# A change to a kernel

A Trainium2 kernel in Tile for eight cores. Each change is traced through the code before it is run; then its result is given, and at the end why.

## The inputs

From the reference program:

~~~python
D_MODEL = 2048
BATCH = 1
SEQ = 256
DEPTH = 1
CHUNK = 64
EPS = 1e-6
NEG_INF = -1e30
D_MIX = D_MODEL
DIFF_WIDTH = D_MIX // 2
GMLP_WIDTH = D_MIX - DIFF_WIDTH
DIFF_HEADS = 8
DIFF_QK_DIM = DIFF_WIDTH // DIFF_HEADS // 2
DIFF_V_DIM = 2 * DIFF_QK_DIM
ROPE_DIMS = DIFF_QK_DIM // 4
ROPE_THETA = 500000.0
Q_BLOCK = 128
GMLP_GROUPS = 8
GMLP_GROUP_CH = GMLP_WIDTH // GMLP_GROUPS
GMLP_LEN = 128
Q_COLS = DIFF_HEADS * 2 * DIFF_QK_DIM
K_COLS = DIFF_HEADS * 2 * DIFF_QK_DIM
V_COLS = DIFF_HEADS * DIFF_V_DIM
U_COLS = GMLP_WIDTH
Z_COLS = GMLP_WIDTH
IN_COLS = Q_COLS + K_COLS + V_COLS + U_COLS + Z_COLS
PEER_HEADS = 8
PEER_N_KEYS = 128
PEER_N_EXPERTS = PEER_N_KEYS * PEER_N_KEYS
PEER_QUERY_DIM = 256
PEER_HALF = PEER_QUERY_DIM // 2
PEER_TOPK = 16
PEER_TOKEN_BLOCK = 128
kernel_name = "hymba_diffattn_gmlp_peer_block"
_drawn_inputs = setup_float32
def setup_float32(seed: int = 0) -> dict:
    key = jax.random.key(0)
    ks = jax.random.split(key, 20)
    f32 = jnp.float32
    nrm = lambda k, shape, s: jax.random.normal(k, shape, f32) * s
    gain = lambda k, shape: 1.0 + 0.02 * jax.random.normal(k, shape, f32)
    return {
        "x": jax.random.normal(ks[0], (BATCH, SEQ, D_MODEL), f32),
        "mix_norm_g": gain(ks[1], (DEPTH, D_MODEL)),
        "w_in": nrm(ks[2], (DEPTH, D_MODEL, IN_COLS), D_MODEL ** -0.5),
        "lambda_q1": nrm(ks[3], (DEPTH, DIFF_QK_DIM), 0.1),
        "lambda_k1": nrm(ks[4], (DEPTH, DIFF_QK_DIM), 0.1),
        "lambda_q2": nrm(ks[5], (DEPTH, DIFF_QK_DIM), 0.1),
        "lambda_k2": nrm(ks[6], (DEPTH, DIFF_QK_DIM), 0.1),
        "subln_g": gain(ks[7], (DEPTH, DIFF_V_DIM)),
        "gmlp_z_norm_g": gain(ks[8], (DEPTH, GMLP_WIDTH)),
        "gmlp_w_s": nrm(ks[9], (DEPTH, GMLP_GROUPS, GMLP_LEN, GMLP_LEN), GMLP_LEN ** -0.5),
        "gmlp_b_s": gain(ks[10], (DEPTH, GMLP_GROUPS, GMLP_LEN)),
        "gmlp_out_g": gain(ks[11], (DEPTH, GMLP_WIDTH)),
        "w_out": nrm(ks[12], (DEPTH, D_MIX, D_MODEL), D_MIX ** -0.5),
        "ffn_norm_g": gain(ks[13], (DEPTH, D_MODEL)),
        "peer_w_q": nrm(ks[14], (DEPTH, D_MODEL, PEER_HEADS * PEER_QUERY_DIM), D_MODEL ** -0.5),
        "peer_sub_keys": nrm(ks[15], (DEPTH, PEER_HEADS, 2, PEER_N_KEYS, PEER_HALF), PEER_HALF ** -0.5),
        "peer_u": nrm(ks[16], (DEPTH, PEER_N_EXPERTS, D_MODEL), D_MODEL ** -0.5),
        "peer_v": nrm(ks[17], (DEPTH, PEER_N_EXPERTS, D_MODEL), 0.3),
        "final_norm_g": gain(ks[18], (D_MODEL,)),
    }
def setup_float32(seed=0):
    import zlib
    import numpy as np
    out = dict(_drawn_inputs(seed))
    spreads = {}
    factors = {'lambda_q1': 3.294,
     'lambda_q2': 64.0,
     'subln_g': 12.623,
     'gmlp_z_norm_g': 21.557,
     'gmlp_b_s': 18.962,
     'gmlp_out_g': 10.647,
     'ffn_norm_g': 11.407,
     'final_norm_g': 8.046}
    for name, (base, spread) in spreads.items():
        noise = np.random.default_rng([zlib.crc32(name.encode()), seed]).standard_normal(out[name].shape)
        drawn = base * np.exp(spread * noise) if base else spread * noise
        out[name] = __import__('jax').numpy.asarray(drawn.astype(out[name].dtype))
    for name, factor in factors.items():
        out[name] = (out[name] * factor).astype(out[name].dtype)
    return out
def setup_inputs():
    return {k: jnp.asarray(v).astype(jnp.bfloat16) for k, v in setup_float32(0).items()}
~~~

## The kernel

This version passes the check below. Parts that the changes do not touch are left out, as marked.

~~~python
import math
from contextlib import ExitStack
import numpy as np
import concourse.bass as bass
import concourse.tile as tile
from concourse import mybir
from concourse.masks import make_identity
FP32 = mybir.dt.float32
BF16 = mybir.dt.bfloat16
U32 = mybir.dt.uint32
I32 = mybir.dt.int32
ALU = mybir.AluOpType
ACTF = mybir.ActivationFunctionType
AX = mybir.AxisListType
P = 128
S = 256
D = 2048
KD = D // P
NT = S // P
NE = 16
EPS = 1e-6
NEG = -1e30
ALL = ("core_a", "core_b", "hbm")
GROUPS = [list(range(8))]
# ... lines 25 to 37 left out
def _rope_table():
    pos = np.arange(S, dtype=np.float32)
    inv = np.float32(500000.0) ** (-np.arange(0, 16, 2, dtype=np.float32) / np.float32(16))
    ang = pos[:, None] * inv[None, :]
    c, s = np.cos(ang), np.sin(ang)
    tab = np.concatenate([c, c, -s, s], axis=1).astype(np.float32)
    return np.ascontiguousarray(tab.reshape(NT, P, 32).transpose(1, 0, 2))
def kernel(tc, ins, outs):
    nc = tc.nc
    out = outs[0]
    V, A, G, T = nc.vector, nc.scalar, nc.gpsimd, nc.tensor
    sy = nc.sync
    pid = nc.partition_id()
    with ExitStack() as ctx:
# ... lines 52 to 54 left out
        def mm_tile():
            return psmm.tile([P, 512], FP32, name="mm", tag="mm")
        def tr_tile():
            return pstr.tile([P, 1024], BF16, name="tr", tag="tr")
        oA = perm.tile([P, 8, 256], BF16, name="oA")
        oB = perm.tile([P, 8, 256], BF16, name="oB")
        ost = perm.tile([P, 8, 2], FP32, name="ost")
        xA = perm.tile([P, 8, 256], BF16, name="xA")
        xB = perm.tile([P, 8, 256], BF16, name="xB")
        xst = perm.tile([P, 8, 2], FP32, name="xst")
        xres = perm.tile([P, 2, 256], FP32, name="xres")
        sel = [perm.tile([P, 3, 16], FP32, name=f"sel{h}") for h in range(2)]
        Grecv = [perm.tile([P, 8, 256], BF16, name=f"Grecv{h}") for h in range(2)]
        rs = [perm.tile([P, 8, 256], BF16, name=f"rs{h}") for h in range(2)]
        rsl = [perm.tile([P, n], BF16, name=f"rsl{j}") for j, n in enumerate((512, 256, 256))]
        out_all = [perm.tile([P, 8, 256], BF16, name=f"out_all{h}") for h in range(2)]
# ... lines 71 to 77 left out
        nsem = [0]
        def exchange(dst, src, **kw):
            s = cc.sems[nsem[0]]
            nsem[0] += 1
            inc = cc.remote_dma_broadcast_einops(dst, src, remote_sem=s, **kw)
            cc.wait_inc(s, inc, acquire=[dst])
        ET = mybir.EngineType
# ... lines 85 to 87 left out
        mid = mid_cm.__enter__()
        def ring_tile(shape):
            return ring.tile(shape, BF16, name="ring", tag="ring")
        ident = perm.tile([P, P], BF16, name="ident")
        make_identity(nc, ident[:])
        identf = perm.tile([P, P], FP32, name="identf")
        V.tensor_copy(identf[:], ident[:])
        onesb = perm.tile([P, P], BF16, name="onesb")
        V.memset(onesb[:], 1.0)
        onesr = perm.tile([1, P], FP32, name="onesr")
        V.memset(onesr[:], 1.0)
        def busy(n):
            pz = mm_tile()
            for _ in range(n):
                T.matmul(pz[:], lhsT=onesb[:], rhs=onesb[:].rearrange("p (o c) -> p o c", o=1).to_broadcast([P, 4, P]), start=True, stop=True)
        mhalf = perm.tile([P, 4], FP32, name="mhalf")
        V.memset(mhalf[:], -0.5)
        ebase = perm.tile([P, 16], FP32, name="ebase")
        V.memset(ebase[:], math.e)
        mrow = perm.tile([1, P], BF16, name="mrow")
        V.memset(mrow[:], 0.0)
        V.memset(mrow[:, 0:64], 1.0)
        mcol = perm.tile([1, NT, S], BF16, name="mcol")
        V.memset(mcol[:], 0.0)
        for tt in range(NT):
            V.memset(mcol[:, tt, tt * P + 64:tt * P + 128], NEG)
        iota_b = perm.tile([P, P], BF16, name="iota_b")
        G.iota(iota_b[:], [[1, P]], base=0, channel_multiplier=0, allow_small_or_imprecise_dtypes=True)
        iota16 = perm.tile([P, 16], BF16, name="iota16")
        G.iota(iota16[:], [[1, 16]], base=0, channel_multiplier=0, allow_small_or_imprecise_dtypes=True)
        pmi = mid.tile([P, P], I32, name="pmi")
        G.iota(pmi[:], [[1, P]], base=P, channel_multiplier=-1)
        V.tensor_scalar(pmi[:], pmi[:], 15, None, ALU.bitwise_and)
        pid_blk = perm.tile([P, P], FP32, name="pid_blk")
        V.tensor_scalar(pid_blk[:], pmi[:], 0, None, ALU.is_equal)
        selm = perm.tile([P, 4, P], BF16, name="selm")
# ... lines 124 to 128 left out
        prm = perm.tile([18, P], BF16, name="prm")
        A.dma_start(out=prm[0:16, :], in_=ins["mix_norm_g"][0].rearrange("(k p) -> k p", p=P))
        A.dma_start(out=prm[16:17, :], in_=ins["subln_g"][0:1, :])
        A.dma_start(out=prm[17:18, :], in_=ins["gmlp_out_g"][0:1, :])
# ... lines 133 to 135 left out
        warm = perm.tile([P, 1], FP32, name="warm")
        A.activation(warm[:], mhalf[:, 0:1], ACTF.Exp)
        lamv = perm.tile([1, 4, 64], BF16, name="lamv")
        for i, n in enumerate(("lambda_q1", "lambda_k1", "lambda_q2", "lambda_k2")):
            G.dma_start(out=lamv[:, i, :], in_=ins[n][0:1, :])
        rope = perm.tile([P, NT, 32], FP32, name="rope")
# ... lines 142 to 149 left out
        wsg = perm.tile([P, P], BF16, name="wsg")
        sy.dma_start(out=rope[:], in_=rope_d[:, :, :])
        gz = perm.tile([P, P], BF16, name="gz")
        bsb = perm.tile([P, P], BF16, name="bsb")
        for i, f in enumerate((2, 4, 3)):
            for kq in range(4):
                if (i, kq) == (2, 2):
                    sy.dma_start(out=wsg[:], in_=ins["gmlp_w_s"][0, 0])
                    sy.dma_start(out=gz[:], in_=ins["gmlp_z_norm_g"][0:1, :].to_broadcast([P, P]))
                    sy.dma_start(out=bsb[:], in_=ins["gmlp_b_s"][0, 0:1, :].to_broadcast([P, P]))
                sy.dma_start(out=w_vzu[i][:, kq * 4:kq * 4 + 4, :], in_=wsrc[:, kq * 4:kq * 4 + 4, f, bass.ds(pid * P, P)])
        w_u = w_vzu[2]
        ffngb = perm.tile([P, 2], BF16, name="ffngb")
        G.dma_start(out=ffngb[:], in_=ins["ffn_norm_g"][0].rearrange("(p m) -> p m", m=2))
        xown = mid.tile([P, NT, 256], BF16, name="xown")
        def hold(d, gate):
            tc.add_manual_dep(d.ins, gate.ins.name,
                              mybir.DependencyInfo(mybir.DependencyClass.Sync, mybir.DependencyReason.DATA), reason="hold")
        def load_w(src):
            halves = []
            for hh in range(2):
                t = ring.tile([P, 8, 256], BF16, name="ring", tag="ring")
                sy.dma_start(out=t[:], in_=src.rearrange("(k p) c -> p k c", p=P)[:, hh * 8:(hh + 1) * 8, :])
                halves.append(t)
            return halves
        def load_wq(src, gate):
            halves = []
            for hh in range(2):
                t = ring.tile([P, 8, 256], BF16, name="ring", tag="ring")
                d = sy.dma_start(out=t[:], in_=src.rearrange("(p c) n -> p c n", c=KD)[:, hh * 8:(hh + 1) * 8, :])
                if hh == 0:
                    hold(d, gate)
                halves.append(t)
            return halves
        PE_TILES = (0, 1, 2, 6, 10)
        usrc = ins["peer_u"][0].rearrange("(e p) d -> e p d", p=P)
        ublk = ins["peer_u"][0].rearrange("(e b j) (a d) -> e a j b d", b=4, j=32, a=4)
        vsrc = ins["peer_v"][0].rearrange("(e p) d -> e p d", p=P)
        def ring_load(src, e):
            t = ring.tile([P, D], BF16, name="ring", tag="ring")
            return t, sy.dma_start(out=t[:], in_=src[e])
        def rstd_of(pool, ss, n, name):
            k = ss.shape[-1]
            ms = pool.tile([P, k], FP32, name=name + "_ms")
            V.tensor_scalar(ms[:], ss, 1.0 / n, EPS, ALU.mult, ALU.add)
            r = pool.tile([P, k], FP32, name=name + "_r")
            G.tensor_tensor(r[:], ms[:], mhalf[:, 0:k], ALU.pow)
            return r
        def free_bcast(pool, r, name):
            pb = mm_tile()
            for tt in range(NT):
                T.matmul(pb[:, tt * P:(tt + 1) * P], lhsT=r[:, tt:tt + 1].to_broadcast([P, P]), rhs=identf[:],
                         start=True, stop=True)
            if name is None:
                return pb
            rb = pool.tile([P, S], FP32, name=name)
            A.copy(rb[:], pb[:, 0:S])
            return rb
        u_t = []
        UT = {}
        v_t = []
        def load_u(n, gate=None):
            for _ in range(n):
                if len(u_t) < NE:
                    e = len(u_t)
                    if e in PE_TILES:
                        t, d = ring_load(usrc, e)
                    else:
                        t = ring.tile([P, 4, 512], BF16, name="ring", tag="ring")
                        d = [sy.dma_start(out=t[32 * a:32 * (a + 1)], in_=ublk[e, a]) for a in range(4)][0]
                    u_t.append(t)
                    if gate is not None:
                        hold(d, gate)
                        gate = None
        halves = [0]
        def ut_half(eng=None):
            i, hh = divmod(halves[0], 2)
            if i >= len(PE_TILES):
                return
            e = PE_TILES[i]
            if hh == 0:
                UT[e] = ring.tile([P, KD, P], BF16, name="ring", tag="ring")
            if hh and eng is None:
                pt = psmm.tile([P, 1024], BF16, name="mm", tag="mm")
            else:
                pt = tr_tile()
            for j in range(8):
                kk = hh * 8 + j
                T.transpose(pt[:, j * P:(j + 1) * P],
                            u_t[e][:].rearrange("p (i c) -> p c i", c=KD)[:, kk], ident[:])
            dst = UT[e][:, hh * 8:(hh + 1) * 8, :]
            if hh or eng is not None:
                A.copy(dst, pt[:].rearrange("p (a b) -> p a b", b=P))
            else:
                V.tensor_copy(dst, pt[:].rearrange("p (a b) -> p a b", b=P))
            halves[0] += 1
        dve_tiles = [e for e in range(NE) if e not in PE_TILES]
        def ut_dve(parts=(0, 2)):
            e = dve_tiles[0]
            if parts[0] == 0:
                UT[e] = ring.tile([P, KD, P], BF16, name="ring", tag="ring")
            if parts[-1] == 2:
                dve_tiles.pop(0)
            for b in parts:
                V.transpose(UT[e][:, :, 32 * b:32 * (b + 2)].rearrange("p c (b j) -> p b c j", b=2),
                            u_t[e][:, b:b + 2, :].rearrange("p b (i c) -> p b c i", c=KD))
        def ut_trans(n, act_only=False):
            for _ in range(2 * n):
                ut_half(A if act_only else None)
        keys = perm.tile([P, 2, P], BF16, name="keys")
        w_out = load_w(ins["w_out"][0])
        sy.dma_start(out=xown[:], in_=x2d.rearrange("(t p) d -> p t d", p=P)[:, :, bass.ds(pid * 256, 256)])
        load_u(1)
        busy(6)
        ptp = tr_tile()
        T.transpose(ptp[:, 0:18], prm[0:18, :], ident[0:18, 0:18])
        prmT = perm.tile([P, 18], FP32, name="prmT")
# ... lines 267 to 269 left out
        ffngf = perm.tile([P, 2], FP32, name="ffngf")
        G.tensor_copy(ffngf[:], ffngb[:])
        subgf = perm.tile([P, 1], FP32, name="subgf")
        V.tensor_scalar(subgf[:], prmT[:, 16:17], 0.8, None, ALU.mult)
        ssxp = perm.tile([P, 2, NT], FP32, name="ssxp")
        ssx = perm.tile([P, NT], FP32, name="ssx")
        def ssq(E, tt, o):
            junk = mid.tile([P, 1024], BF16, name="junk", tag=f"junk{E is A}")
            src = xt[tt][:, o * 1024:(o + 1) * 1024]
            if E is A:
                A.activation(junk[:], src, ACTF.Square, accum_out=ssxp[:, o, tt:tt + 1])
            else:
                E.scalar_tensor_tensor(junk[:], src, 1.0, src, ALU.mult, ALU.mult, accum_out=ssxp[:, o, tt:tt + 1])
        xT = [ring_tile([P, 8, S]) for _ in range(2)]
        for o in range(2):
            for tt in range(NT):
                pt = tr_tile() if o == 0 else psmm.tile([P, 1024], BF16, name="mm", tag="mm")
# ... lines 287 to 292 left out
                for j in range(na):
                    A.activation(xT[o][:, j, tt * P:(tt + 1) * P], pt[:, j * P:(j + 1) * P], ACTF.Copy,
                                 scale=mixgf[:, 8 + j:9 + j])
                V.tensor_tensor(xT[o][:, na:8, tt * P:(tt + 1) * P],
                                pt[:, na * P:1024].rearrange("p (k t) -> p k t", k=8 - na),
                                mixgf[:, o * 8 + na:(o + 1) * 8].rearrange("p (k o) -> p k o", o=1).to_broadcast([P, 8 - na, P]),
                                ALU.mult)
        ssq(A, 0, 1)
        ssq(V, 1, 1)
        V.tensor_add(ssx[:], ssxp[:, 0, :], ssxp[:, 1, :])
        ps = [mm_tile() for _ in range(2)]
        for m in range(2):
            T.matmul(ps[m][:], lhsT=mrow[:], rhs=mcol[:], start=True, stop=False)
        rx = rstd_of(perm, ssx[:], D, "rx")
        ljunk = mid.tile([1, 2, 64], FP32, name="ljunk")
        lsum = mid.tile([1, 2], FP32, name="lsum")
        for i in range(2):
            V.scalar_tensor_tensor(ljunk[:, i, :], lamv[:, 2 * i, :], 1.0, lamv[:, 2 * i + 1, :], ALU.mult, ALU.mult,
                                   accum_out=lsum[:, i:i + 1])
        lexp = mid.tile([1, 2], FP32, name="lexp")
        A.activation(lexp[:], lsum[:], ACTF.Exp)
        nlam1 = mid.tile([1, 1], FP32, name="nlam1")
        V.scalar_tensor_tensor(nlam1[:], lexp[:, 1:2], -(0.8 - 0.6 * math.exp(0.0)), lexp[:, 0:1], ALU.add, ALU.subtract)
        pj = [mm_tile() for _ in range(NT)]
        wsT = mid.tile([P, P], BF16, name="wsT")
        keysT = perm.tile([P, 2, P], BF16, name="keysT")
        for kk in range(KD):
            for tt in range(NT):
                T.matmul(pj[tt][:, 0:256], lhsT=xT[kk // 8][:, kk % 8, tt * P:(tt + 1) * P], rhs=w_qk[kk // 8][:, kk % 8],
                         start=kk == 0, stop=kk == KD - 1)
        pvz = {}
        def vz_proj(i, g):
            w = w_vzu[i]
            if g == 0:
                pvz[i] = [mm_tile() for _ in range(NT)]
            for kk in range(g * 4, g * 4 + 4):
                for tt in range(NT):
                    T.matmul(pvz[i][tt][:, 0:P], lhsT=xT[kk // 8][:, kk % 8, tt * P:(tt + 1) * P], rhs=w[:, kk, :],
                             start=kk == 0, stop=kk == KD - 1)
        qk = mid.tile([P, NT, 4, 64], BF16, name="qk")
        cx = mid.tile([P, NT, 32], FP32, name="cx")
        v_sb = mid.tile([P, NT, P], BF16, name="v_sb")
        for tt in range(NT):
            pjv = pj[tt][:, 0:256].rearrange("p (a b) -> p a b", a=4)
            A.activation(qk[:, tt, :, 16:64], pjv[:, :, 16:64], ACTF.Copy, scale=rx[:, tt:tt + 1])
        ta = mid.tile([P, NT, 4, 16], FP32, name="ta")
        tb = mid.tile([P, NT, 4, 16], FP32, name="tb")
        for tt in range(NT):
            V.tensor_scalar(cx[:, tt], rope[:, tt], rx[:, tt:tt + 1], None, ALU.mult)
        def rt(tt, a, b):
            return cx[:, tt, a:b].rearrange("p (o c) -> p o c", o=1).to_broadcast([P, 4, b - a])
        for tt in range(NT):
            pjv = pj[tt][:, 0:256].rearrange("p (a b) -> p a b", a=4)
# ... lines 346 to 349 left out
        pl = tr_tile()[:, 0:2].bitcast(FP32)
        T.matmul(pl, lhsT=onesr[:], rhs=nlam1[:], start=True, stop=True)
        nlam = mid.tile([P, 1], FP32, name="nlam")
        busy(3)
# ... lines 354 to 357 left out
        qkT = mid.tile([P, 2, S], BF16, name="qkT")
        V.tensor_copy(qkT[:], pt[:, 0:512].rearrange("p (a b) -> p a b", a=2))
        for tt in range(NT):
            nk = (tt + 1) * P
            for m in range(2):
                T.matmul(ps[m][:, tt * S:tt * S + nk], lhsT=qkT[m * 64:(m + 1) * 64, 0, tt * P:(tt + 1) * P],
                         rhs=qkT[m * 64:(m + 1) * 64, 1, 0:nk], start=False, stop=tt == 1)
        for g in range(4):
            vz_proj(0, g)
        for g in range(4):
            vz_proj(1, g)
        aa = []
        att = []
        mxs = []
        for tt in range(NT):
            nk = (tt + 1) * P
            mx = mid.tile([P, 2], FP32, name=f"mx{tt}")
            for m in range(2):
                V.reduce_max(mx[:, m:m + 1], ps[m][:, tt * S:tt * S + nk], AX.X)
            V.tensor_scalar(mx[:], mx[:], -0.125, None, ALU.mult)
            mxs.append(mx)
        for tt in range(NT):
            nk = (tt + 1) * P
            mx = mxs[tt]
            zs = mid.tile([P, 2], FP32, name=f"zs{tt}")
            pr = mid.tile([P, 2, S], FP32, name=f"pr{tt}")
            for m in range(2):
                A.activation(pr[:, m, 0:nk], ps[m][:, tt * S:tt * S + nk], ACTF.Exp, bias=mx[:, m:m + 1], scale=0.125,
                             accum_out=zs[:, m:m + 1])
            att.append((zs, pr))
        V.tensor_copy(nlam[:], pl)
        A.activation(warm[:], mhalf[:, 0:1], ACTF.Gelu_apprx_tanh)
        ut = mid.tile([P, S], FP32, name="ut")
        for tt in range(NT):
            nk = (tt + 1) * P
            zs, pr = att[tt]
            V.reciprocal(zs[:], zs[:])
            V.tensor_mul(zs[:, 1:2], zs[:, 1:2], nlam[:])
            V.tensor_scalar(pr[:, 1, 0:nk], pr[:, 1, 0:nk], zs[:, 1:2], None, ALU.mult)
            a = mid.tile([P, S], BF16, name=f"aa{tt}")
            V.scalar_tensor_tensor(a[:, 0:nk], pr[:, 0, 0:nk], zs[:, 0:1], pr[:, 1, 0:nk], ALU.mult, ALU.add)
            aa.append(a)
        for tt in range(NT):
            V.tensor_scalar(v_sb[:, tt, :], pvz[0][tt][:, 0:P], rx[:, tt:tt + 1], None, ALU.mult)
        pt = tr_tile()
        aT = mid.tile([P, 3, P], BF16, name="aT")
        T.transpose(pt[:, 0:P], aa[0][:, 0:P], ident[:])
        for kb in range(2):
            T.transpose(pt[:, (1 + kb) * P:(2 + kb) * P], aa[1][:, kb * P:(kb + 1) * P], ident[:])
        A.copy(aT[:], pt[:, 0:3 * P].rearrange("p (a b) -> p a b", a=3))
        zz = mid.tile([P, NT, P], FP32, name="zz")
        for tt in range(NT):
            A.activation(zz[:, tt, :], pvz[1][tt][:, 0:P], ACTF.Gelu_apprx_tanh, scale=rx[:, tt:tt + 1])
        rxb = free_bcast(mid, rx, None)
        rxs = mid.tile([P, S], FP32, name="rxs")
        ssz = mid.tile([P, NT], FP32, name="ssz")
        zj = mid.tile([P, NT, P], FP32, name="zj")
        for tt in range(NT):
            V.scalar_tensor_tensor(zj[:, tt], zz[:, tt], 1.0, zz[:, tt], ALU.mult, ALU.mult, accum_out=ssz[:, tt:tt + 1])
        zo_ms = mid.tile([P, 2], FP32, name="zo_ms")
        V.tensor_scalar(zo_ms[:, 0:2], ssz[:], 1.0 / P, EPS, ALU.mult, ALU.add)
        op = mm_tile()
        T.matmul(op[:, 0:P], lhsT=v_sb[:, 0, :], rhs=aT[:, 0, :], start=True, stop=True)
        for kb in range(2):
            T.matmul(op[:, P:2 * P], lhsT=v_sb[:, kb, :], rhs=aT[:, 1 + kb, :], start=kb == 0, stop=kb == 1)
        pu = mm_tile()
        def u_proj(k0, k1):
            for kk in range(k0, k1):
                T.matmul(pu[:, 0:S], lhsT=w_u[:, kk, :], rhs=xT[kk // 8][:, kk % 8, :], start=kk == 0, stop=kk == KD - 1)
        o_sb = mid.tile([P, S], FP32, name="o_sb")
        osq = mid.tile([P, S], BF16, name="osq")
        A.activation(osq[:], op[:, 0:S], ACTF.Square)
        V.tensor_copy(o_sb[:], op[:, 0:S])
        A.copy(rxs[:], rxb[:, 0:S])
        oss = mm_tile()
        for tt in range(NT):
            T.matmul(oss[:, tt:tt + 1], lhsT=osq[:, tt * P:(tt + 1) * P], rhs=onesb[:, 0:1], start=True, stop=True)
        u_proj(0, 8)
        pw = tr_tile()
        T.transpose(pw[:, 0:P], wsg[:], ident[:])
        u_proj(8, 10)
        rz = mid.tile([P, 2], FP32, name="rz")
        G.tensor_tensor(rz[:], zo_ms[:], mhalf[:, 0:2], ALU.pow)
        ro = rstd_of(mid, oss[:, 0:2], P, "ro")
        zn = mid.tile([P, NT, P], BF16, name="zn")
        for tt in range(NT):
            V.scalar_tensor_tensor(zn[:, tt], zz[:, tt], rz[:, tt:tt + 1], gz[:], ALU.mult, ALU.mult)
        V.tensor_copy(wsT[:], pw[:, 0:P])
        V.memset(wsT[64:128, 0:64], 0.0)
        rob = free_bcast(mid, ro, None)
        sA = mid.tile([P, S], BF16, name="sA")
        V.scalar_tensor_tensor(sA[:], o_sb[:], subgf[:], rob[:, 0:S], ALU.mult, ALU.mult)
        exchange(oA[:], sA[:], repeat="R p f -> S p R f")
        u_proj(10, 12)
        pg = mm_tile()
        for tt in range(NT):
            T.matmul(pg[:, tt * P:(tt + 1) * P], lhsT=zn[:, tt], rhs=wsT[:], start=True, stop=True)
        gt = mid.tile([P, NT, P], FP32, name="gt")
        V.tensor_tensor(gt[:], pg[:, 0:S].rearrange("p (a b) -> p a b", a=2),
                        bsb[:].rearrange("p (o b) -> p o b", o=1).to_broadcast([P, NT, P]), ALU.add)
        u_proj(12, KD)
        V.tensor_mul(ut[:], pu[:, 0:S], rxs[:])
        A.activation(ut[:], ut[:], ACTF.Gelu_apprx_tanh)
        gm = mid.tile([P, S], FP32, name="gm")
        V.tensor_mul(gm[:], gt[:].rearrange("p a b -> p (a b)"), ut[:])
        sB = mid.tile([P, S], BF16, name="sB")
        V.tensor_scalar(sB[:], gm[:], outgf, None, ALU.mult)
        exchange(oB[:], sB[:], repeat="R p f -> S p R f")
        gst = mid.tile([P, 2], FP32, name="gst")
        gsq = mid.tile([P, S], BF16, name="gsq")
        A.activation(gsq[:], gm[:], ACTF.Square)
        busy(3)
        gss = mm_tile()
        for tt in range(NT):
            T.matmul(gss[:, tt:tt + 1], lhsT=gsq[:, tt * P:(tt + 1) * P], rhs=onesb[:, 0:1], start=True, stop=True)
        V.tensor_copy(gst[:], gss[:, 0:2])
        exchange(ost[:], gst[:], repeat="R p f -> S p R f")
        gate_tile = mid.tile([1, 4], FP32, name="gate_tile")
        gates = [G.memset(gate_tile[:, 0:1], 0.0)]
        xoT = mid.tile([P, 2, S], FP32, name="xoT")
        po = tr_tile()
        for m in range(2):
            for tt in range(NT):
                T.transpose(po[:, m * 256 + tt * P: m * 256 + (tt + 1) * P], xown[:, tt, m::2], ident[:])
        A.copy(xoT[:], po[:, 0:512])
        load_u(3, gates[0])
        def sum_stat(pool, stats, n, name):
            st = pool.tile([P, NT], FP32, name=name + "_st")
            V.tensor_reduce(st[:], stats.rearrange("p r t -> p t r"), AX.X, ALU.add)
            return rstd_of(pool, st[:], n, name)
# ... lines 488 to 491 left out
        x2T = mid.tile([P, 2, S], FP32, name="x2T")
# ... lines 493 to 495 left out
        xag = mid.tile([P, 2, S], FP32, name="xag")
# ... lines 497 to 499 left out
        xs0 = mid.tile([P, 256], BF16, name="xs0")
        xs1 = mid.tile([P, 256], BF16, name="xs1")
        xs_st = mid.tile([P, 2], FP32, name="xs_st")
        sq = mid.tile([P, 2, S], BF16, name="sq")
        t1 = mid.tile([P, 2, S], FP32, name="t1")
        for m in range(2):
            for k in range(8):
                T.matmul(pB[m][:, 0:S], lhsT=w_out[1][:, k, m::2], rhs=oB[:, k, :], start=k == 0, stop=k == 7)
            if m == 0:
                rgb = free_bcast(mid, rg, "rgb")
        for m in range(2):
            V.tensor_mul(t1[:, m, :], pB[m][:, 0:S], rgb[:])
            xs = xs1 if m else xs0
            V.scalar_tensor_tensor(xs[:], t1[:, m, :], ffngf[:, m:m + 1], xag[:, m, :], ALU.mult, ALU.add)
            exchange(xB[:] if m else xA[:], xs[:], repeat="R (l c) t -> S (R l) c t", sizes={"c": 8})
        for m in range(2):
            V.tensor_add(x2T[:, m, :], x2T[:, m, :], t1[:, m, :])
            A.activation(sq[:, m, :], x2T[:, m, :], ACTF.Square)
        for _ in range(4):
            ut_half()
        xr_s = perm.tile([P, 2, 256], FP32, name="xr_s")
        pr_ = mm_tile()
        for h in range(2):
            for m in range(2):
                T.transpose(pr_[:, h * 256 + m * P: h * 256 + (m + 1) * P], x2T[:, m, h * P:(h + 1) * P], identf[:])
        A.copy(xr_s[:].rearrange("p h (n m) -> p h m n", m=2), pr_[:].rearrange("p (h m n) -> p h m n", h=2, m=2))
        pss = mm_tile()
        for tt in range(NT):
            for m in range(2):
                T.matmul(pss[:, tt:tt + 1], lhsT=sq[:, m, tt * P:(tt + 1) * P], rhs=onesb[:, 0:1],
                         start=m == 0, stop=m == 1)
        V.tensor_copy(xs_st[:], pss[:, 0:2])
        exchange(xst[:], xs_st[:], repeat="R p f -> S p R f")
        gates.append(G.memset(gate_tile[:, 1:2], 0.0))
        for _ in range(2):
            ut_half()
        w_q = load_wq(ins["peer_w_q"][0], gates[1])
        sy.dma_start(out=keys[:], in_=ins["peer_sub_keys"][0, 0].rearrange("c k d -> k c d"))
        load_u(12)
        mid_cm.__exit__(None, None, None)
        late = ctx.enter_context(tc.sbuf_pool(name="late", bufs=1, reuse_waits="tile"))
        x2n = late.tile([P, KD, S], BF16, name="x2n")
        qT = late.tile([P, 2, S], BF16, name="qT")
        s12 = late.tile([P, NT, 2, P], FP32, name="s12")
        actT = late.tile([P, NE, S], BF16, name="actT")
# ... lines 545 to 547 left out
        def act(e):
            pa = mm_tile()
            for n in range(KD):
                kk = 2 * (n % 8) + n // 8
                T.matmul(pa[:, 0:S], lhsT=UT[e][:, kk, :], rhs=x2n[:, kk, :], start=n == 0, stop=n == KD - 1)
            A.activation(actT[:, e, :], pa[:, 0:S], ACTF.Gelu_apprx_tanh)
        pre_ps = [mm_tile() for _ in range(2)]
        for mm in range(2):
            for e in range(2):
                if mm and e:
                    rnb = free_bcast(late, rn, "rnb")
                for c in range(8):
                    T.matmul(pre_ps[e][:, 0:S], lhsT=UT[e][:, 2 * c + mm, :], rhs=(xB if mm else xA)[:, c, :],
                             start=mm == 0 and c == 0, stop=mm == 1 and c == 7)
        rnbb = rnb[:].rearrange("p (o t) -> p o t", o=1)
        x2nv = x2n[:].rearrange("p (c m) t -> p m c t", m=2)
        for mm in range(2):
            for c2 in range(4):
                eng = V if c2 == 0 or (c2, mm) == (1, 0) else G
                eng.tensor_mul(x2nv[:, mm, 2 * c2:2 * c2 + 2, :], (xB if mm else xA)[:, 2 * c2:2 * c2 + 2, :],
                               rnbb.to_broadcast([P, 2, S]))
        exchange(xres[:], xr_s[:], rearrange="R (S l) h n -> S (R l) h n")
        for e in range(2):
            pre = late.tile([P, S], FP32, name=f"pre{e}")
# ... lines 572 to 586 left out
        for tt in range(NT):
# ... lines 588 to 590 left out
        for tt in range(NT):
# ... lines 592 to 594 left out
        def topk(tt, E, mid_work=None, late_work=None):
            v16 = late.tile([P, 2, 16], FP32, name=f"v16_{tt}")
            i16 = late.tile([P, 2, 16], U32, name=f"i16_{tt}")
            s2 = late.tile([P, 2, P], FP32, name=f"s2_{tt}", tag="s2_")
            for c in range(2):
                V.max(v16[:, c, 0:8], s12[:, tt, c, :])
            for c in range(2):
                V.match_replace(s2[:, c], v16[:, c, 0:8], s12[:, tt, c, :], -3e38)
            for c in range(2):
                V.max(v16[:, c, 8:16], s2[:, c])
            cand = late.tile([P, 16, 16], FP32, name=f"cand{tt}", tag="cand")
            V.tensor_add(cand[:], v16[:, 0, :].rearrange("p (i o) -> p i o", o=1).to_broadcast([P, 16, 16]),
                         v16[:, 1:2, :].to_broadcast([P, 16, 16]))
            for c in range(2):
                V.max_index(i16[:, c, 0:8], v16[:, c, 0:8], s12[:, tt, c, :])
            cf = cand[:].rearrange("p a b -> p (a b)")
            best = late.tile([P, 16], FP32, name=f"best{tt}")
            ci = late.tile([P, 16], U32, name=f"ci{tt}")
            c2 = late.tile([P, 256], FP32, name=f"c2_{tt}", tag="c2_")
            V.max(best[:, 0:8], cf)
            for c in range(2):
                V.max_index(i16[:, c, 8:16], v16[:, c, 8:16], s2[:, c])
            V.match_replace(c2[:], best[:, 0:8], cf, -3e38)
            ib = late.tile([P, 2, 16], BF16, name=f"ib_{tt}")
            V.tensor_copy(ib[:], i16[:])
            V.max(best[:, 8:16], c2[:])
            nb = late.tile([P, 1], FP32, name=f"nb{tt}")
            V.tensor_scalar(nb[:], best[:, 0:1], -1.0, None, ALU.mult)
            ge = late.tile([P, 16], FP32, name=f"ge{tt}")
            zg = late.tile([P, 1], FP32, name=f"zg{tt}")
            V.tensor_scalar(ge[:], best[:], nb[:], None, ALU.add)
            G.tensor_tensor(ge[:], ebase[:], ge[:], ALU.pow)
            if mid_work:
                mid_work()
            pack = late.tile([P, 3, 16], FP32, name=f"pack{tt}")
            V.max_index(ci[:, 0:8], best[:, 0:8], cf)
            V.max_index(ci[:, 8:16], best[:, 8:16], c2[:])
            ij = late.tile([P, 2, 16], U32, name=f"ij{tt}")
            V.tensor_scalar(ij[:, 0, :], ci[:], 4, None, ALU.logical_shift_right)
            V.tensor_scalar(ij[:, 1, :], ci[:], 15, None, ALU.bitwise_and)
            ijb = late.tile([P, 2, 16], BF16, name=f"ijb{tt}")
            V.tensor_copy(ijb[:], ij[:])
            oh = late.tile([P, 2, 16, 16], BF16, name=f"oh{tt}")
            for c in range(2):
                V.tensor_tensor(oh[:, c], iota16[:].rearrange("p (o i) -> p o i", o=1).to_broadcast([P, 16, 16]),
                                ijb[:, c, :].rearrange("p (k o) -> p k o", o=1).to_broadcast([P, 16, 16]), ALU.is_equal)
            for c in range(2):
                E.tensor_mul(oh[:, c], oh[:, c], ib[:, c:c + 1, :].to_broadcast([P, 16, 16]))
            if late_work:
                late_work()
            V.tensor_reduce(pack[:, 0:2, :], oh[:], AX.X, ALU.add)
            V.tensor_reduce(zg[:], ge[:], AX.X, ALU.add)
            V.reciprocal(zg[:], zg[:])
            V.tensor_scalar(pack[:, 2, :], ge[:], zg[:], None, ALU.mult)
            return pack
        def send_sel(tt, pack):
            pd = mm_tile()
            for v in range(3):
                T.transpose(pd[0:16, v * P:(v + 1) * P], pack[:, v, :], identf[:])
            sel_s = late.tile([16, 3, P], FP32, name=f"sel_s{tt}")
            A.copy(sel_s[:], pd[0:16, 0:384].rearrange("p (a b) -> p a b", a=3))
            exchange(sel[tt][:], sel_s[:], rearrange="R k v (S t) -> S (R k) v t")
        def onehots(h, by_act, by_pool):
            oa = late.tile([P, 16, P], BF16, name="oa", tag="oa")
            ob = late.tile([P, 16, P], BF16, name="ob", tag="ob")
            for t in range(16):
                eng = G if t < by_pool else V
                eng.tensor_scalar(oa[:, t, :], iota_b[:], sel[h][:, 0, t:t + 1], sel[h][:, 2, t:t + 1], ALU.is_equal, ALU.mult)
                if t >= by_act:
                    V.tensor_scalar(ob[:, t, :], iota_b[:], sel[h][:, 1, t:t + 1], None, ALU.is_equal)
            oab[h] = (oa, ob)
        def onehots_act(h, t0, t1):
            ob = oab[h][1]
            for t in range(t0, t1):
                A.activation(ob[:, t, :], iota_b[:], ACTF.Square, bias=sel[h][:, 1, t:t + 1], scale=-1.0)
            A.activation(ob[:, t0:t1, :], ob[:, t0:t1, :], ACTF.Relu, bias=1.0, scale=-1.0)
        def gate(h):
            oa, ob = oab[h]
            Gs = late.tile([P, P, 16], BF16, name=f"Gs{h}", tag="Gs")
            for t4 in range(4):
                pgm = mm_tile()
                for j in range(4):
                    t = t4 * 4 + j
                    T.matmul(pgm[:, j * P:(j + 1) * P], lhsT=ob[:, t, :], rhs=oa[:, t, :], start=True, stop=True)
                gsrc = pgm[:].rearrange("p (t e) -> p e t", t=4)
                if t4 % 2 or h == 0:
                    A.copy(Gs[:, :, t4 * 4:(t4 + 1) * 4], gsrc)
                else:
                    V.tensor_copy(Gs[:, :, t4 * 4:(t4 + 1) * 4], gsrc)
            exchange(Grecv[h][:], Gs[:].rearrange("p e t -> p (e t)"), rearrange="R p (S f) -> S p R f")
        aTt = late.tile([P, NE, S], BF16, name="aTt")
        def a_mult(h, g):
            V.tensor_mul(
                aTt[:, g * 4:(g + 1) * 4, h * P:(h + 1) * P].rearrange("p e (s l) -> p e s l", s=8),
                actT[:, g * 4:(g + 1) * 4, h * P:(h + 1) * P].rearrange("p e (s l) -> p e s l", s=8),
                Grecv[h][:].rearrange("p s (e l) -> p e s l", e=NE)[:, g * 4:(g + 1) * 4],
            )
        def load_v(n, gate=None):
            for _ in range(n):
                dq, eg = divmod(len(v_t), 4)
                t = ring.tile([P, 4, 512], BF16, name="ring", tag="ring")
                d = sy.dma_start(out=t[:], in_=vsrc[eg * 4:eg * 4 + 4, :, dq * 512:(dq + 1) * 512].rearrange("e p d -> p e d"))
                v_t.append(t)
                if gate is not None:
                    hold(d, gate)
                    gate = None
        def after():
            return G.memset(gate_late[:], 0.0)
        gate_late = late.tile([1, 4], FP32, name="gate_late")
        ut_dve()
        ut_dve()
        pack0 = topk(0, G, None, ut_dve)
        ut_dve()
        ut_dve()
        for e in range(3, NE):
            act(e)
            if e in (3, 4, 5, 6):
                ut_half(A)
            if e == 6:
                send_sel(0, pack0)
                load_v(8, after())
                onehots(0, 16, 6)
                for _ in range(5):
                    ut_dve()
            if e in (6, 7, 8, 9):
                onehots_act(0, 4 * (e - 6), 4 * (e - 5))
            if e == 11:
                gate(0)
                load_v(7, after())
        for g in range(3):
            a_mult(0, g)
        pack1 = topk(1, V, lambda: a_mult(0, 3))
        fing = perm.tile([P, 256], BF16, name="fing")
        for q in range(8):
            sy.dma_start(out=fing[q * 16:(q + 1) * 16, :],
                         in_=ins["final_norm_g"].rearrange("(q n) -> q n", q=8)[q:q + 1, :].to_broadcast([16, 256]))
        eps_t = perm.tile([P, 1], FP32, name="eps_t")
        V.memset(eps_t[:], EPS)
        def vprod(h, dqs, hooks={}):
            n = len(dqs)
            part = ring_tile([P, 2048])
            for i, dq in enumerate(dqs):
                pv = mm_tile()
                for e in range(NE):
                    if (dq, e) in hooks:
                        hooks[(dq, e)]()
                    T.matmul(pv[:], lhsT=aTt[:, e, h * P:(h + 1) * P], rhs=v_t[dq * 4 + e // 4][:, e % 4, :],
                             start=e == 0, stop=e == NE - 1)
                c = i * 512
                if i == n - 1:
                    V.tensor_copy(part[:, c:c + 256], pv[:, 0:256])
                    A.copy(part[:, c + 256:c + 512], pv[:, 256:512])
                elif i % 2:
                    V.tensor_copy(part[:, c:c + 512], pv[:])
                else:
                    A.copy(part[:, c:c + 512], pv[:])
            p0 = 32 * dqs[0]
            if h and n == 1:
                exchange(rsl[0][:], part[:, 0:512], rearrange="R (S l) f -> S (R l) f")
                return
            exchange(rs[h][p0:p0 + 32 * n], part[:, 0:512 * n], rearrange="R (S l) (q n) -> S (q l) R n", sizes={"q": 2 * n})
        def square_sum(h, y, p0, p1):
            yj = late.tile([P, 256], FP32, name="yj", tag="yj")
            A.activation(yj[p0:p1], y, ACTF.Square, accum_out=sy_[h][p0:p1])
        def local_sum(h, np_):
            t = late.tile([P, 256], FP32, name=f"y{h}")
            V.tensor_reduce(t[0:np_], rs[h][0:np_].rearrange("p r n -> p n r"), AX.X, ALU.add)
            V.tensor_add(t[0:np_], t[0:np_], xres[0:np_, h, :])
            square_sum(h, t[0:np_], 0, np_)
            return t
        def last_sum(j):
            if j == 0:
                T.matmul(py[:, 0:256], lhsT=identf[:], rhs=xres[:, 1, :], start=True, stop=False)
            for q in range(2):
                T.matmul(py[:, 0:256], lhsT=selm[:, 2 * j + q, :], rhs=rsl[1 + q][:] if j else rsl[0][:, q * 256:(q + 1) * 256],
                         start=False, stop=(j, q) == (1, 1))
        def final(h, parts, nq):
            pst = mm_tile()
            T.matmul(pst[:, 0:1], lhsT=pid_blk[:], rhs=sy_[h][:], start=True, stop=True)
            ry = late.tile([P, 1], FP32, name=f"ry{h}")
            A.activation(ry[:], pst[:, 0:1], ACTF.Sqrt, bias=eps_t[:], scale=1.0 / D)
            V.reciprocal(ry[:], ry[:])
            ofin = late.tile([P, 256], BF16, name=f"ofin{h}")
            odst = out[0].rearrange("(h t) d -> h t d", h=2)
            for y, p0, p1 in parts:
                V.scalar_tensor_tensor(ofin[p0:p1], y, ry[p0:p1, 0:1], fing[p0:p1], ALU.mult, ALU.mult)
                for q in range(p0 // 16, p1 // 16, nq):
                    dst = out_all[h][:, q:q + nq, :]
# ... lines 783 to 799 left out
        sy_ = [late.tile([P, 1], FP32, name=f"sy{h}") for h in range(2)]
        ys = {}
        def sum0():
            ys[0] = local_sum(0, P)
# ... lines 804 to 808 left out
        py = mm_tile()
# ... lines 810 to 814 left out
~~~

## The check

Each version is built for the chip and then run in the instruction-level simulator with its race detector on. The run must end, and the outputs must be finite and agree with the reference within bounds. A version can fail by a data race, a semaphore race, a deadlock, NaN or inf, wrong values, a read of memory that it has not written, or a refusal by the build. The simulator fills memory that was never written with NaN and refuses most reads of bytes that still belong to an earlier tile. Tile gives a tile its slot at its first write; tiles of one tag take their slots in the order in which the code first writes them, while other ready work may be reordered; a deadlock over slots is found when the kernel is built.

## Change 1, to the kernel above

~~~diff
--- before.py
+++ after.py
@@ -181,7 +181,7 @@
                     hold(d, gate)
                 halves.append(t)
             return halves
-        PE_TILES = (0, 1, 2, 6, 10)
+        PE_TILES = (0, 1, 5, 6, 10)
         usrc = ins["peer_u"][0].rearrange("(e p) d -> e p d", p=P)
         ublk = ins["peer_u"][0].rearrange("(e b j) (a d) -> e a j b d", b=4, j=32, a=4)
         vsrc = ins["peer_v"][0].rearrange("(e p) d -> e p d", p=P)
@@ -259,7 +259,6 @@
         keys = perm.tile([P, 2, P], BF16, name="keys")
         w_out = load_w(ins["w_out"][0])
         sy.dma_start(out=xown[:], in_=x2d.rearrange("(t p) d -> p t d", p=P)[:, :, bass.ds(pid * 256, 256)])
-        load_u(1)
         busy(6)
         ptp = tr_tile()
         T.transpose(ptp[:, 0:18], prm[0:18, :], ident[0:18, 0:18])
@@ -300,9 +299,9 @@
         ssq(A, 0, 1)
         ssq(V, 1, 1)
         V.tensor_add(ssx[:], ssxp[:, 0, :], ssxp[:, 1, :])
-        ps = [mm_tile() for _ in range(2)]
-        for m in range(2):
-            T.matmul(ps[m][:], lhsT=mrow[:], rhs=mcol[:], start=True, stop=False)
+        ps = [mm_tile() for _ in range(NT)]
+        for tt in range(NT):
+            T.matmul(ps[tt][:], lhsT=mrow[:], rhs=mcol[:, tt:tt + 1, :].to_broadcast([1, 2, S]), start=True, stop=False)
         rx = rstd_of(perm, ssx[:], D, "rx")
         ljunk = mid.tile([1, 2, 64], FP32, name="ljunk")
         lsum = mid.tile([1, 2], FP32, name="lsum")
@@ -360,11 +359,11 @@
         for tt in range(NT):
             nk = (tt + 1) * P
             for m in range(2):
-                T.matmul(ps[m][:, tt * S:tt * S + nk], lhsT=qkT[m * 64:(m + 1) * 64, 0, tt * P:(tt + 1) * P],
-                         rhs=qkT[m * 64:(m + 1) * 64, 1, 0:nk], start=False, stop=tt == 1)
+                T.matmul(ps[tt][:, m * S:m * S + nk], lhsT=qkT[m * 64:(m + 1) * 64, 0, tt * P:(tt + 1) * P],
+                         rhs=qkT[m * 64:(m + 1) * 64, 1, 0:nk], start=False, stop=m == 1)
         for g in range(4):
             vz_proj(0, g)
-        for g in range(4):
+        for g in range(3):
             vz_proj(1, g)
         aa = []
         att = []
@@ -372,8 +371,7 @@
         for tt in range(NT):
             nk = (tt + 1) * P
             mx = mid.tile([P, 2], FP32, name=f"mx{tt}")
-            for m in range(2):
-                V.reduce_max(mx[:, m:m + 1], ps[m][:, tt * S:tt * S + nk], AX.X)
+            V.reduce_max(mx[:], ps[tt][:].rearrange("p (m k) -> p m k", m=2)[:, :, 0:nk], AX.X)
             V.tensor_scalar(mx[:], mx[:], -0.125, None, ALU.mult)
             mxs.append(mx)
         for tt in range(NT):
@@ -382,7 +380,7 @@
             zs = mid.tile([P, 2], FP32, name=f"zs{tt}")
             pr = mid.tile([P, 2, S], FP32, name=f"pr{tt}")
             for m in range(2):
-                A.activation(pr[:, m, 0:nk], ps[m][:, tt * S:tt * S + nk], ACTF.Exp, bias=mx[:, m:m + 1], scale=0.125,
+                A.activation(pr[:, m, 0:nk], ps[tt][:, m * S:m * S + nk], ACTF.Exp, bias=mx[:, m:m + 1], scale=0.125,
                              accum_out=zs[:, m:m + 1])
             att.append((zs, pr))
         V.tensor_copy(nlam[:], pl)
@@ -405,17 +403,8 @@
         for kb in range(2):
             T.transpose(pt[:, (1 + kb) * P:(2 + kb) * P], aa[1][:, kb * P:(kb + 1) * P], ident[:])
         A.copy(aT[:], pt[:, 0:3 * P].rearrange("p (a b) -> p a b", a=3))
-        zz = mid.tile([P, NT, P], FP32, name="zz")
-        for tt in range(NT):
-            A.activation(zz[:, tt, :], pvz[1][tt][:, 0:P], ACTF.Gelu_apprx_tanh, scale=rx[:, tt:tt + 1])
-        rxb = free_bcast(mid, rx, None)
+        vz_proj(1, 3)
         rxs = mid.tile([P, S], FP32, name="rxs")
-        ssz = mid.tile([P, NT], FP32, name="ssz")
-        zj = mid.tile([P, NT, P], FP32, name="zj")
-        for tt in range(NT):
-            V.scalar_tensor_tensor(zj[:, tt], zz[:, tt], 1.0, zz[:, tt], ALU.mult, ALU.mult, accum_out=ssz[:, tt:tt + 1])
-        zo_ms = mid.tile([P, 2], FP32, name="zo_ms")
-        V.tensor_scalar(zo_ms[:, 0:2], ssz[:], 1.0 / P, EPS, ALU.mult, ALU.add)
         op = mm_tile()
         T.matmul(op[:, 0:P], lhsT=v_sb[:, 0, :], rhs=aT[:, 0, :], start=True, stop=True)
         for kb in range(2):
@@ -428,26 +417,37 @@
         osq = mid.tile([P, S], BF16, name="osq")
         A.activation(osq[:], op[:, 0:S], ACTF.Square)
         V.tensor_copy(o_sb[:], op[:, 0:S])
+        rxb = free_bcast(mid, rx, None)
+        zz = mid.tile([P, NT, P], FP32, name="zz")
+        for tt in range(NT):
+            A.activation(zz[:, tt, :], pvz[1][tt][:, 0:P], ACTF.Gelu_apprx_tanh, scale=rx[:, tt:tt + 1])
+        oss = mm_tile()
+        for tt in range(NT):
+            T.matmul(oss[:, tt:tt + 1], lhsT=osq[:, tt * P:(tt + 1) * P], rhs=onesb[:, 0:1], start=True, stop=True)
+        ro = rstd_of(mid, oss[:, 0:2], P, "ro")
         A.copy(rxs[:], rxb[:, 0:S])
-        oss = mm_tile()
-        for tt in range(NT):
-            T.matmul(oss[:, tt:tt + 1], lhsT=osq[:, tt * P:(tt + 1) * P], rhs=onesb[:, 0:1], start=True, stop=True)
-        u_proj(0, 8)
+        ssz = mid.tile([P, NT], FP32, name="ssz")
+        zj = mid.tile([P, NT, P], FP32, name="zj")
+        for tt in range(NT):
+            V.scalar_tensor_tensor(zj[:, tt], zz[:, tt], 1.0, zz[:, tt], ALU.mult, ALU.mult, accum_out=ssz[:, tt:tt + 1])
+        zo_ms = mid.tile([P, 2], FP32, name="zo_ms")
+        V.tensor_scalar(zo_ms[:, 0:2], ssz[:], 1.0 / P, EPS, ALU.mult, ALU.add)
+        rz = mid.tile([P, 2], FP32, name="rz")
+        G.tensor_tensor(rz[:], zo_ms[:], mhalf[:, 0:2], ALU.pow)
+        u_proj(0, 4)
+        rob = free_bcast(mid, ro, None)
+        u_proj(4, 8)
+        sA = mid.tile([P, S], BF16, name="sA")
+        V.scalar_tensor_tensor(sA[:], o_sb[:], subgf[:], rob[:, 0:S], ALU.mult, ALU.mult)
+        exchange(oA[:], sA[:], repeat="R p f -> S p R f")
         pw = tr_tile()
         T.transpose(pw[:, 0:P], wsg[:], ident[:])
         u_proj(8, 10)
-        rz = mid.tile([P, 2], FP32, name="rz")
-        G.tensor_tensor(rz[:], zo_ms[:], mhalf[:, 0:2], ALU.pow)
-        ro = rstd_of(mid, oss[:, 0:2], P, "ro")
         zn = mid.tile([P, NT, P], BF16, name="zn")
         for tt in range(NT):
             V.scalar_tensor_tensor(zn[:, tt], zz[:, tt], rz[:, tt:tt + 1], gz[:], ALU.mult, ALU.mult)
         V.tensor_copy(wsT[:], pw[:, 0:P])
         V.memset(wsT[64:128, 0:64], 0.0)
-        rob = free_bcast(mid, ro, None)
-        sA = mid.tile([P, S], BF16, name="sA")
-        V.scalar_tensor_tensor(sA[:], o_sb[:], subgf[:], rob[:, 0:S], ALU.mult, ALU.mult)
-        exchange(oA[:], sA[:], repeat="R p f -> S p R f")
         u_proj(10, 12)
         pg = mm_tile()
         for tt in range(NT):
@@ -531,11 +531,9 @@
         V.tensor_copy(xs_st[:], pss[:, 0:2])
         exchange(xst[:], xs_st[:], repeat="R p f -> S p R f")
         gates.append(G.memset(gate_tile[:, 1:2], 0.0))
-        for _ in range(2):
-            ut_half()
         w_q = load_wq(ins["peer_w_q"][0], gates[1])
         sy.dma_start(out=keys[:], in_=ins["peer_sub_keys"][0, 0].rearrange("c k d -> k c d"))
-        load_u(12)
+        load_u(13)
         mid_cm.__exit__(None, None, None)
         late = ctx.enter_context(tc.sbuf_pool(name="late", bufs=1, reuse_waits="tile"))
         x2n = late.tile([P, KD, S], BF16, name="x2n")
@@ -683,8 +681,8 @@
                     V.tensor_copy(Gs[:, :, t4 * 4:(t4 + 1) * 4], gsrc)
             exchange(Grecv[h][:], Gs[:].rearrange("p e t -> p (e t)"), rearrange="R p (S f) -> S p R f")
         aTt = late.tile([P, NE, S], BF16, name="aTt")
-        def a_mult(h, g):
-            V.tensor_mul(
+        def a_mult(h, g, eng=V):
+            eng.tensor_mul(
                 aTt[:, g * 4:(g + 1) * 4, h * P:(h + 1) * P].rearrange("p e (s l) -> p e s l", s=8),
                 actT[:, g * 4:(g + 1) * 4, h * P:(h + 1) * P].rearrange("p e (s l) -> p e s l", s=8),
                 Grecv[h][:].rearrange("p s (e l) -> p e s l", e=NE)[:, g * 4:(g + 1) * 4],
@@ -708,12 +706,12 @@
         ut_dve()
         for e in range(3, NE):
             act(e)
-            if e in (3, 4, 5, 6):
+            for _ in range({3: 2, 4: 2, 6: 1, 7: 1}.get(e, 0)):
                 ut_half(A)
             if e == 6:
                 send_sel(0, pack0)
                 load_v(8, after())
-                onehots(0, 16, 6)
+                onehots(0, 16, 9)
                 for _ in range(5):
                     ut_dve()
             if e in (6, 7, 8, 9):
@@ -721,9 +719,9 @@
             if e == 11:
                 gate(0)
                 load_v(7, after())
-        for g in range(3):
-            a_mult(0, g)
-        pack1 = topk(1, V, lambda: a_mult(0, 3))
+        for g in range(4):
+            a_mult(0, g, G if g > 1 else V)
+        pack1 = topk(1, V)
         fing = perm.tile([P, 256], BF16, name="fing")
         for q in range(8):
             sy.dma_start(out=fing[q * 16:(q + 1) * 16, :],
@@ -741,10 +739,7 @@
                     T.matmul(pv[:], lhsT=aTt[:, e, h * P:(h + 1) * P], rhs=v_t[dq * 4 + e // 4][:, e % 4, :],
                              start=e == 0, stop=e == NE - 1)
                 c = i * 512
-                if i == n - 1:
-                    V.tensor_copy(part[:, c:c + 256], pv[:, 0:256])
-                    A.copy(part[:, c + 256:c + 512], pv[:, 256:512])
-                elif i % 2:
+                if i % 2 and i < n - 1:
                     V.tensor_copy(part[:, c:c + 512], pv[:])
                 else:
                     A.copy(part[:, c:c + 512], pv[:])
~~~

### Trace

1. Diff in order, no judgement.
 - `PE_TILES`: e=2 goes to the DVE path, e=5 to the PE path (tags ring, tr).
 - `load_u(1)` removed: the first ring tile for u now comes at `load_u(3, gates[0])`.
 - `ps`: indexed by `tt` instead of `m`; the mask matmul uses `mcol[:, tt:tt+1, :]` broadcast to `[1, 2, S]`.
 - Score matmuls: output `ps[tt][:, m * S:m * S + nk]`, stop at m==1.
 - `vz_proj(1, 3)` delayed; `reduce_max` merged over m; Exp reads re-indexed.
 - zz, rxb, oss, ro, rz, rob, sA and the oA exchange reordered (tag mm).
 - Two `ut_half` removed; `load_u(12)` becomes 13.
 - `a_mult` takes an engine; `ut_half` counts at e=3, 4, 6, 7; `onehots(0, 16, 9)`; groups 2 and 3 of `a_mult` on G; `topk(1, V)`.
 - `vprod`: the last chunk is evacuated by A alone.

2. u tiles. Halves: 4 calls before late give UT0 and UT1. Then e=3 gives two (UT5), e=4 two (UT6), e=6 and e=7 one each (UT10). Total 10 = 5 tiles × 2. act(5) follows e=3, act(6) follows e=4 and act(10) follows e=7. The DVE list is 2,3,4,7,8,9,11..15, still 11 tiles. The printed `ut_dve` calls number 2+1+2+5 = 10, so one tile's transposes lie in left-out lines, as they must have for tile 3. act(2) is also left out; its order against them cannot be seen. Loads total 3+13 = 16. Tile 2 is loaded as `[P, 4, 512]` and tile 5 as `[P, D]`, each matching its reader. The counts close.

3. Ring slots. The order before UT2's first write is u0,u1,u2,UT0,UT1,wq0,wq1,u3..u15. At that point u2..u15 (14) must be held, plus UT2: 15. UT0 and UT1 are freed by `pre_ps`, and wq by the query projection, neither of which needs a later ring tile from the printed lines. The pool size is left out. The passing code loads 15 v tiles in the printed loop before any `part` tile, and they serve both token halves, which suggests at least 16 slots. u10 now stays live past `load_v(8)`, but its second transpose half needs no new ring tile. No cycle is shown.

4. Mask matmul. rhs is `[1, 2, 256]`, N=512, one bank. For tt=0 columns 64..127 and 320..383 get NEG; the second pair lies at m*S+64. For tt=1 columns 192..255 and 448..511. The values are right for both m, and `start=True` covers the whole bank before any score is added.

5. Score matmuls, placement in the array. Quoted: `lhsT=qkT[m * 64:(m + 1) * 64, 0, ...]`, `rhs=qkT[m * 64:(m + 1) * 64, 1, 0:nk]`. For m=0 the operands start at partition 0, K=64; for m=1 at partition 64, K=64. The row tile follows the start partition, so m=0 and m=1 are two different row tiles, and they may run concurrently in the array.
 Before: m=0 wrote `ps[0]` and m=1 wrote `ps[1]`, one mm tile `[P, 512]` FP32 = 2048 bytes = one bank each. Each row tile had a bank of its own.
 Now, by hand:
 - trip 1, tt=0 m=0: rows 0..63, bank of `ps[0]`, columns 0..127, all four quadrants.
 - trip 2, tt=0 m=1: rows 64..127, the same bank, columns 256..383, all four quadrants.
 - trip 3, tt=1 m=0: rows 0..63, bank of `ps[1]`, columns 0..255.
 - trip 4, tt=1 m=1: rows 64..127, bank of `ps[1]`, columns 256..511.

6. Does anything order trip 1 before trip 2? Both are TensorE instructions, both wait only on `V.tensor_copy(qkT[:], ...)`, and neither reads the other's result. Their columns are disjoint. Queue order is the only relation. The Trainium skill's PSUM page states that different row tiles cannot access one PSUM bank at the same time, that software must synchronise them, and that two TensorE writes from different row tiles of one tiling mode into one bank × quadrant raise a collision. Disjoint columns do not help, since the conflict is by bank and quadrant. Starts and ends in program order do not help either: the skill's TensorE page has row-tiled matmuls overlapping with starts about 4 ns apart. Tile gives queue order between two TensorE accesses, which is enough except across row tiles; this is that exception. The suspicion stands: trips 1 and 2 conflict, and so do trips 3 and 4.

7. Could other work fall between? The four matmuls stand next to one another in the code with one shared dependency. Even if the scheduler put something else between them, no completion wait would arise from that. No semaphore or reader between m=0 and m=1 separates them; `reduce_max` reads only after both.

8. `reduce_max` on `[P, 2, nk]` along X gives `[P, 2]`; for tt=0 columns 128..255 of each half are skipped. It waits on both score matmuls. Exp reads the same halves. Legal and correct in index.

9. Reordered mm tiles. First-write order becomes op, rxb, oss, pu, rob, pg. pvz[1] lives until zz, rxb until rxs, op until o_sb, oss until ro's `ms`. By the data, each release depends only on earlier tiles. The delayed `vz_proj(1, 3)` continues an open group in its own bank, with no other `start=True` there. rz, zn and rob are produced before they are read. Exchange order stays oA, oB, so semaphore indices do not move.

10. Late hunks. `G.tensor_mul` takes aTt, actT and Grecv, all bf16 in SBUF, partition plus three free dims; no PSUM. Grecv is acquired as dst of the exchange, the same mechanism by which sel is already read on G. All four groups are written before the use in `vprod`. `onehots` with 9 on G uses SBUF only, and t=0..15 are all covered. In `vprod`, n=1 takes A.copy of 512 columns; n=4 gives A, V, A, A, and every column is written.

11. Weighing. Values, shapes and the printed tile counts hold. The left-out act(2) order and ring size remain unseen and are not charged. The fault is the regrouping of `ps`: two 64-row tiles now write one bank back to back with only queue order between them, on every core and every schedule. The forecast is a PSUM bank conflict reported as a data race at the score matmuls.

Verdict before the run: it fails with a data race (chance of passing: 9 in 100).

### Result

The version failed with a data race.

~~~text
concourse.bass_interp.WorkerRaceCondition: Worker process crashed during simulation: 1 (exit code 1), 2 (exit code 1), 3 (exit code 1), 4 (exit code 1), 5 (exit code 1), 6 (exit code 1), 7 (exit code 1), 8 (exit code 1)
Worker 1 raised bass_rust.PsumBankConflict: PSUM bank conflict (core 0): PE WRITE(mm_313) and the earlier PE WRITE(mm_313) both use PSUM bank 4, partitions 0-31, and nothing orders them: the earlier instruction is PE instruction #163 and engine PE is only synchronized with PE instructions through #161. PSUM collision: two Tensor Engine matmuls from different row tiles (stationary operands at SBUF partitions 0 and 64, tiling mode 64x128) write the same PSUM bank quadrant (partitions 0-127 and 0-127) without ordering. The PE array runs different row tiles of one tiling mode concurrently; on trn2 [cut]
Prior Instruction I-396 :  PE Matmult out=[dt.float32@mm_313_set:[[512, 128], [1, 128]]] in=[dt.bfloat16@qkT_394_set+256:[[512, 64], [1, 128]], dt.bfloat16@qkT_394_set:[[512, 64], [1, 128]]] start_tensor_calc=False stop_tensor_calc=False tile_size=(64, 128) tile_position=(0, 0) ldweights=False  layer=timed_kernel
Current Instruction I-397 :  PE Matmult out=[dt.float32@mm_313_set+256:[[512, 128], [1, 128]]] in=[dt.bfloat16@qkT_394_set+33024:[[512, 64], [1, 128]], dt.bfloat16@qkT_394_set+32768:[[512, 64], [1, 128]]] start_tensor_calc=False stop_tensor_calc=True tile_size=(64, 128) tile_position=(64, 0) ldweights=False  update:S[PE_88]+=2 layer=timed_kernel
Prior Instruction Traceback:
File "kernel.py", line 362, in kernel
T.matmul(ps[tt][:, m * S:m * S + nk], lhsT=qkT[m * 64:(m + 1) * 64, 0, tt * P:(tt + 1) * P],
~~~

## Trying a fix

Steps 5 and 6 found this. The message's I-396 and I-397 are trips 1 and 2, at tile positions (0, 0) and (64, 0), both writing mm_313 in PSUM bank 4. Indexing `ps` by `m` again gives each row tile its own bank.

~~~diff
--- before.py
+++ after.py
@@ -300,7 +300,7 @@
         ssq(V, 1, 1)
         V.tensor_add(ssx[:], ssxp[:, 0, :], ssxp[:, 1, :])
-        ps = [mm_tile() for _ in range(NT)]
-        for tt in range(NT):
-            T.matmul(ps[tt][:], lhsT=mrow[:], rhs=mcol[:, tt:tt + 1, :].to_broadcast([1, 2, S]), start=True, stop=False)
+        ps = [mm_tile() for _ in range(2)]
+        for m in range(2):
+            T.matmul(ps[m][:], lhsT=mrow[:], rhs=mcol[:], start=True, stop=False)
         rx = rstd_of(perm, ssx[:], D, "rx")
         ljunk = mid.tile([1, 2, 64], FP32, name="ljunk")
@@ -360,6 +360,6 @@
             nk = (tt + 1) * P
             for m in range(2):
-                T.matmul(ps[tt][:, m * S:m * S + nk], lhsT=qkT[m * 64:(m + 1) * 64, 0, tt * P:(tt + 1) * P],
-                         rhs=qkT[m * 64:(m + 1) * 64, 1, 0:nk], start=False, stop=m == 1)
+                T.matmul(ps[m][:, tt * S:tt * S + nk], lhsT=qkT[m * 64:(m + 1) * 64, 0, tt * P:(tt + 1) * P],
+                         rhs=qkT[m * 64:(m + 1) * 64, 1, 0:nk], start=False, stop=tt == 1)
         for g in range(4):
             vz_proj(0, g)
@@ -372,5 +372,6 @@
             nk = (tt + 1) * P
             mx = mid.tile([P, 2], FP32, name=f"mx{tt}")
-            V.reduce_max(mx[:], ps[tt][:].rearrange("p (m k) -> p m k", m=2)[:, :, 0:nk], AX.X)
+            for m in range(2):
+                V.reduce_max(mx[:, m:m + 1], ps[m][:, tt * S:tt * S + nk], AX.X)
             V.tensor_scalar(mx[:], mx[:], -0.125, None, ALU.mult)
             mxs.append(mx)
@@ -381,5 +382,5 @@
             pr = mid.tile([P, 2, S], FP32, name=f"pr{tt}")
             for m in range(2):
-                A.activation(pr[:, m, 0:nk], ps[tt][:, m * S:m * S + nk], ACTF.Exp, bias=mx[:, m:m + 1], scale=0.125,
+                A.activation(pr[:, m, 0:nk], ps[m][:, tt * S:tt * S + nk], ACTF.Exp, bias=mx[:, m:m + 1], scale=0.125,
                              accum_out=zs[:, m:m + 1])
             att.append((zs, pr))
~~~

Each score bank again receives only one row tile's score writes, as in the passing kernel, and the masks lie at `tt * S` where the scores land. The count stays at two mm tiles, now both held until the tt=1 Exp reads. The main risk is a second fault, hidden so far, in the reordered norms, the u tiles or the Pool multiplies, all of which come after the collision. Chance of passing: 87 in 100.

The patched version passed the check.

The run confirms that keeping each score bank to one row tile's score writes clears the collision and that the rest of the change passes; it was not run on a chip. It does not prove any other hunk alone. The patch cures the fault by choice of bank and puts no wait between the score matmuls. It gives up the grouping of `ps` by `tt` and the merged `reduce_max`, so both score tiles stay held until the tt=1 Exp reads. No other printed place needs mending.

## Why change 1 failed

The deciding rule is in the Trainium skill's PSUM page: row tiles of one tiling mode may run at the same time, so two of them may not write one bank × quadrant unordered, disjoint columns or not. Before the change the index `m` protected these lines, since it picked both the row tile and the bank.

The fault would also arise on a chip: the skill page records error 1004 at four or more fp32 columns per matmul, and here there are 128.

The trace in hindsight. Steps 5 and 6 decided it, and they hold. Trips 3 and 4, the tt=1 pair, repeat the conflict with 256 columns each, but the run stopped before them.

Unproved rather than false: step 10's "n=4 gives A, V, A, A, and every column is written" describes the new branch correctly, but no printed call shows n=4; that count is a guess. Step 2's order of `act(2)` and step 3's slot count rest on left-out lines, and step 3's "at least 16 slots" is a guess from the v loads. Step 7's "no completion wait would arise from that" and step 11's "every schedule" are unproved as well, since the failing run shows one schedule only.

The doubts on ring slots, the reordered mm tiles and the Pool `a_mult` are settled only as far as the check goes: the patched version leaves those lines alone and passes.

To carry over. When a change regroups PSUM outputs of matmuls from different row tiles of one tiling mode, such as K=64 operands at partitions 0 and 64, check that no two of these row tiles write the same bank and quadrant with only queue order between them; disjoint columns are not enough. Here every output covers all four quadrants, so separate banks keep them apart.
